# Two-layer network of token mixers, cross-attention, gated FFN and RMS norms

A Trainium2 kernel in raw Bass for eight cores, and a series of changes to it. Each change is traced through the code, then its result is given.

Each of eight cores runs six phases over two halves of its 2,048 tokens, with activations held as eight 128-row tiles per 512-token block. `Prog.add` records each operation on one engine stream, derives its dependencies from the `Slot` objects declared as reads and writes, and keeps a function that `emit` calls later to issue the instruction behind its semaphore waits. A norm squares its tiles on the Scalar engine, sums them with ones matmuls in a reserved PSUM bank, obtains the reciprocal root with `Ln` and `Exp`, and scales on the Vector engine. Norm steps are queued in `dq` and released between matmul groups. Buffers of different phases share SBUF from `u0`, and `phase_fence` makes the slots of a new phase wait for the accesses of the old one.

## The inputs

The reference program's inputs, by name, type and shape, before any split over the cores:

~~~text
x: float32 [2, 8192, 1024]
mem: float32 [2, 256, 1024]
g_mix: float32 [2, 1024]
g_xattn: float32 [2, 1024]
g_mem: float32 [2, 1024]
g_ffn: float32 [2, 1024]
g_final: float32 [1024]
ev_w_in: float32 [1, 1024, 2560]
ev_a_conv_w: float32 [1, 31, 512]
ev_a_conv_b: float32 [1, 512]
ev_a_ln_g: float32 [1, 512]
ev_a_ln_b: float32 [1, 512]
ev_b_conv_w: float32 [1, 3, 512]
ev_b_conv_b: float32 [1, 512]
ev_w_out: float32 [1, 1024, 1024]
od_w_in: float32 [1, 1024, 2048]
od_c_ln_g: float32 [1, 1024]
od_c_ln_b: float32 [1, 1024]
od_w_s: float32 [1, 8, 128, 128]
od_b_s: float32 [1, 8, 128]
od_w_out: float32 [1, 1024, 1024]
xa_w_q: float32 [2, 1024, 1024]
xa_w_k: float32 [2, 1024, 1024]
xa_w_v: float32 [2, 1024, 1024]
xa_w_o: float32 [2, 1024, 1024]
ffn_w_gate: float32 [2, 1024, 2816]
ffn_w_up: float32 [2, 1024, 2816]
ffn_w_down: float32 [2, 2816, 1024]
~~~

## The kernel

This version passes the check below. Parts that the changes do not touch are left out, as marked.

~~~python
import numpy as np
import concourse.bass as bass
import concourse.mybir as mybir
from concourse.bass_utils import run_bass_kernel_spmd
F32 = mybir.dt.float32
BF16 = mybir.dt.bfloat16
AF = mybir.ActivationFunctionType
ALU = mybir.AluOpType
NCORES = 8
D = 1024
KC = 8
SEQ = 8192
TCORE = 2048
TH = 1024
NHALF = 2
TT = 512
NTT = TH // TT
HALO = 16
XROWS = TH + 2 * HALO
DFF = 2816
FC = DFF // 128
NMEM = 256
NS = 8
WSLOT = 2048
RMS_EPS = 1e-6
LN_EPS = 1e-5
SB_BASE = 16512
SB_LIMIT = 229376
V_GMIX, V_GXA, V_GMEM, V_GFFN, V_GFIN = 0, 16, 32, 48, 64
V_LAG, V_LAB, V_CBW, V_CBB, V_LCG, V_LCB, NV = 72, 76, 80, 92, 96, 104, 112
NPH = 8
CPB = 128 // NPH
NG = 512 // CPB
ML = TH // NPH
ME = ML + 4
NSH = 5
NWM = 4
class Slot:
    __slots__ = ("name", "w", "r")
    def __init__(self, name):
        self.name = name
        self.w = None
        self.r = {}
def _flat(x):
    if isinstance(x, Slot):
        return [x]
    return [s for y in x for s in _flat(y)]
class Op:
    __slots__ = ("eng", "fn", "deps", "idx", "need_inc", "dma", "dma_val")
class Ring:
    def __init__(self, items):
        self.items = items
        self.i = 0
    def next(self):
        it = self.items[self.i % len(self.items)]
        self.i += 1
        return it
class Prog:
    ENGS = ("pe", "act", "dve", "pool", "sp")
    def __init__(self):
        self.streams = {e: [] for e in self.ENGS}
        self.dma_cnt = {}
        self.final_dma = set()
    def add(self, eng, fn, reads=(), writes=(), dma=None):
        o = Op()
        o.eng, o.fn, o.dma, o.need_inc, o.idx, o.dma_val = eng, fn, dma, False, None, None
        reads, writes = _flat(reads), _flat(writes)
        deps = {}
        for s in reads:
            if s.w is not None:
                deps[id(s.w)] = s.w
        for s in writes:
            if s.w is not None:
                deps[id(s.w)] = s.w
            for r in s.r.values():
                deps[id(r)] = r
        for s in reads:
            s.r[eng if dma is None else ("dma", id(o))] = o
        for s in writes:
            s.w = o
            s.r = {}
        deps.pop(id(o), None)
        o.deps = []
        for d in deps.values():
            if d.dma is None and dma is None and d.eng == "pe" and eng == "pe":
                continue
            o.deps.append(d)
            if d.dma is None:
                d.need_inc = True
        if dma is not None:
            self.dma_cnt[dma] = self.dma_cnt.get(dma, 0) + 16
            o.dma_val = self.dma_cnt[dma]
        self.streams[eng].append(o)
        return o
    EPOCH = 500
    def assign(self):
        neps = {}
        for e in self.ENGS:
            c = 0
            for o in self.streams[e]:
                if o.dma is None and o.need_inc:
                    o.idx = (c // self.EPOCH, c % self.EPOCH + 1)
                    c += 1
            neps[e] = (c + self.EPOCH - 1) // self.EPOCH
        return neps
    def emit(self, nc, block, esem, dsem):
        def make(name):
            ops = self.streams[name]
            def body(e):
                waited = {}
                for o in ops:
                    need = {}
                    for d in o.deps:
                        if d.dma is not None:
                            key, val, h = ("d", d.dma), d.dma_val, dsem[d.dma]
                        else:
                            key, val, h = ("e", d.eng, d.idx[0]), d.idx[1], esem[(d.eng, d.idx[0])]
                        if need.get(key, (0, None))[0] < val:
                            need[key] = (val, h)
                    for key, (val, h) in need.items():
                        if key[0] == "e":
                            later = [k for k in waited if k[0] == "e" and k[1] == key[1] and k[2] > key[2]]
                            if later:
                                continue
                        if waited.get(key, 0) < val:
                            e.wait_ge(h, val)
                            waited[key] = val
                    ins = o.fn(e)
                    if o.dma is not None:
                        ins.then_inc(dsem[o.dma], 16)
                    elif o.need_inc:
                        ins.then_inc(esem[(name, o.idx[0])], 1)
                if name == "sp":
                    for nm in sorted(self.final_dma):
                        e.wait_ge(dsem[nm], self.dma_cnt[nm])
            return body
        block.tensor(make("pe"))
        block.scalar(make("act"))
        block.vector(make("dve"))
        block.gpsimd(make("pool"))
        block.sync(make("sp"))
class Buf:
    __slots__ = ("t", "slot", "dma")
    def __init__(self, t, slot, dma=None):
        self.t = t
        self.slot = slot
        self.dma = dma
class Builder:
    def __init__(self):
        self.nc = bass.Bass("TRN2", target_bir_lowering=False)
        self.P = Prog()
        self.off = SB_BASE
        self.bank_i = 0
        self.ws_i = 0
        self.dq = []
        self.tickc = 0
        self.tick_n = 2
        self.reserved = set()
        self.diag_done = False
        self.xb = {}
        self._declare_dram()
        self._alloc()
    def sb(self, name, shape, dtype):
        sz = 4 if dtype == F32 else 2
        n = 1
        for s in shape[1:]:
            n *= s
        off = (self.off + 31) // 32 * 32
        t = self.nc.alloc_sbuf_tensor_at(name, list(shape), dtype, offset=off)
        self.off = off + n * sz
        assert self.off <= SB_LIMIT, (name, self.off)
        return t
    def _declare_dram(self):
        nc = self.nc
        def din(name, shape):
            return nc.dram_tensor(name, list(shape), F32, kind="ExternalInput").ap()
        self.x_in = din("x_in", [NHALF * NTT, KC // 2, 128, 2 * TT])
        self.xh_in = din("xh_in", [NHALF, 128, KC * 2 * HALO])
        self.mem = din("mem", [128, KC * NMEM])
        self.vecs = din("vecs", [128, NV])
        self.lnc = din("lnc", [2, D])
        self.convw = din("convw", [128, NG * NSH * NPH])
        self.aD = nc.dram_tensor("aD", [2, NPH, 128, 2 * ME], BF16, kind="Internal").ap()
        self.od_w_s = din("od_w_s", [128, 8, 128])
        self.ev_w_in = din("ev_w_in", [D * 2560])
        self.ev_w_out = din("ev_w_out", [D * D])
        self.od_w_in = din("od_w_in", [D * 2048])
        self.od_w_out = din("od_w_out", [D * D])
        self.xa_w = {n: din("xa_w_" + n, [2, D * D]) for n in "qkvo"}
        self.ffn_w_gate = din("ffn_w_gate", [2, D * DFF])
        self.ffn_w_up = din("ffn_w_up", [2, D * DFF])
        self.ffn_w_down = din("ffn_w_down", [2, DFF * D])
        self.out = nc.dram_tensor("out", [NHALF * NTT, KC // 2, 128, 2 * TT], F32, kind="ExternalOutput").ap()
    def _alloc(self):
        nc = self.nc
        S = Slot
        self.hb = [self.sb(f"hT{i}", [128, KC, TT], F32) for i in range(4)]
        self.hb_s = [[S(f"hT{i}_{k}") for k in range(KC)] for i in range(4)]
        h_end, self.off = self.off, self.off - 2 * KC * TT * 4
# ... lines 200 to 202 left out
        self.off = h_end
        self.nT = self.sb("nT", [128, KC, TH], BF16)
        self.nT_s = [[S(f"nT{k}_{t}") for t in range(NTT)] for k in range(KC)]
        self.hTh = self.sb("hTh", [128, KC, 2 * HALO], F32)
        self.hTh_s = [S(f"hTh{k}") for k in range(KC)]
# ... lines 208 to 210 left out
        self.ident_s = S("ident")
        self.ones = self.sb("ones", [128, 128], BF16)
        self.ones_s = S("ones")
        self.vec = self.sb("vec", [128, NV], F32)
        self.vec_s = S("vec")
# ... lines 216 to 222 left out
        SD = nc.vector.BN_STATS_DIM
# ... lines 224 to 233 left out
        self.wbuf_s = [S(f"wbuf{i}") for i in range(NS)]
        self.sqr = Ring([Buf(self.sb(f"sq{i}", [128, TT], BF16), S(f"sq{i}")) for i in range(4)])
        self.rsr = Ring([Buf(self.sb(f"rs{i}", [128, TT], F32), S(f"rs{i}")) for i in range(2)])
        self.t32 = Ring([Buf(self.sb(f"t32_{i}", [128, TT], F32), S(f"t32_{i}")) for i in range(4)])
        self.memnT = self.sb("memnT", [128, 2, KC, NMEM], BF16)
        self.memnT_s = [S("memnT0"), S("memnT1")]
# ... lines 240 to 257 left out
        self.off = a1
        self.yB = self.sb("yB", [128, 4, TH], BF16)
        self.yB_s = [[S(f"yB{k}_{t}") for t in range(NTT)] for k in range(4)]
        self.off = a2
        self.mst = self.sb("mst", [128, KC, NMEM], F32)
        self.mst_s = S("mst")
        self.off = a2
        self.b_ext = self.sb("b_ext", [128, 4, XROWS], BF16)
# ... lines 266 to 271 left out
        self.yA = self.sb("yA", [128, 4, NPH, ML], BF16)
        self.yA_s = [[S(f"yA{k}")] * NTT for k in range(4)]
        assert self.off <= a3
        self.off = a3
        u_end = self.off
        self.off = u0
        self.y = self.sb("y", [128, KC, TH], BF16)
        self.y_s = [[S(f"y{k}_{t}") for t in range(NTT)] for k in range(KC)]
        self.v_ln = self.sb("v_ln", [128, 8, D], BF16)
        self.v_ln_s = [S(f"v_ln{c}") for c in range(8)]
        u_end = max(u_end, self.off)
        self.off = u0
        self.vg4 = self.sb("vg4", [128, 4, D], F32)
        self.vg4_s = [S(f"vg4_{c}") for c in range(4)]
        self.off = u0
        self.qT = self.sb("qT", [128, KC, TH], BF16)
        self.qT_s = [[S(f"qT{k}_{t}") for t in range(NTT)] for k in range(KC)]
        self.oT = self.sb("oT", [128, KC, TH], BF16)
        self.oT_s = [[S(f"oT{k}_{t}") for t in range(NTT)] for k in range(KC)]
        self.pT = Ring([Buf(self.sb(f"pT{i}", [128, 2, TT], BF16), S(f"pT{i}")) for i in range(2)])
        self.kT = self.sb("kT", [128, KC, NMEM], BF16)
        self.kT_s = [S(f"kT{m}") for m in range(KC)]
        self.vv = self.sb("vv", [128, 2, D], BF16)
        self.vv_s = [S(f"vv{m}") for m in range(2)]
        u_end = max(u_end, self.off)
        self.off = u0
        self.hid = self.sb("hid", [128, FC, TH], BF16)
        self.hid_s = [[S(f"hid{f}_{t}") for t in range(NTT)] for f in range(FC)]
        u_end = max(u_end, self.off)
        self.off = u_end
        self.union_slot = S("union")
        self.ps = [nc.alloc_psum_tensor(f"ps{i}", [128, TT], F32) for i in range(8)]
        self.ps_s = [S(f"ps{i}") for i in range(8)]
    def bank(self):
        for _ in range(16):
            b = self.bank_i % 8
            self.bank_i += 1
            if b in self.reserved:
                continue
            sl = self.ps_s[b]
            if sl.w is not None and not sl.r:
                continue
            return b
        raise RuntimeError("no free PSUM bank")
    def push(self, key, fn, lag=2):
        self.dq.append((fn, key, self.tickc + lag))
    def tick(self, n=None):
        self.tickc += 1
        n = self.tick_n if n is None else n
        while n > 0 and self.dq and self.dq[0][2] <= self.tickc:
            self.dq.pop(0)[0]()
            n -= 1
    def want(self, key):
        while any(e[1] == key for e in self.dq):
            self.dq.pop(0)[0]()
    def flush(self, keep=None):
        kept = []
        while self.dq:
            e = self.dq.pop(0)
            if keep is not None and e[1] == keep:
                kept.append(e)
            else:
                e[0]()
        self.dq = kept + self.dq
    def norm_job(self, key, src_k, src_s, n, gcol, dst_k, dst_s):
        P = self.P
        st = {"b": None, "cnt": 0, "r": None}
        def sq(k):
            if st["b"] is None:
                st["b"] = self.bank()
                self.reserved.add(st["b"])
            b = st["b"]
            ps = self.ps[b]
            first, last = st["cnt"] == 0, st["cnt"] == KC - 1
            st["cnt"] += 1
            q = self.sqr.next()
            P.add("act", lambda e: e.activation(out=q.t[:, 0:n], in_=src_k(k), func=AF.Square),
                  reads=[src_s[k]], writes=[q.slot])
            P.add("pe", lambda e: e.matmul(ps[:, 0:n], lhsT=self.ones[:, :], rhs=q.t[:, 0:n], start=first, stop=last),
                  reads=[q.slot, self.ones_s], writes=[self.ps_s[b]])
        def rstd():
            assert st["cnt"] == KC
            st["r"] = self.rstd_bc(st["b"], n, 1.0 / D, RMS_EPS)
            self.reserved.discard(st["b"])
        def scale(k):
            r = st["r"]
            P.add("dve", lambda e: e.scalar_tensor_tensor(out=dst_k(k), in0=src_k(k),
                                                          scalar=self.vec[:, gcol + k:gcol + k + 1],
                                                          in1=r.t[:, 0:n], op0=ALU.mult, op1=ALU.mult),
                  reads=[src_s[k], r.slot, self.vec_s], writes=[dst_s[k]])
        class J:
            pass
        j = J()
        j.key, j.sq, j.rstd, j.scale, j.st = key, sq, rstd, scale, st
        def scale_with(other, k):
            st["r"] = other.st["r"]
            scale(k)
        j.scale_with = scale_with
        return j
    def push_finish(self, j, lag):
        self.push(j.key, j.rstd, lag)
        for k in range(0, KC, 2):
            self.push(j.key, lambda k=k: (j.scale(k), j.scale(k + 1)), lag)
    def main_job(self, h, tt, gcol):
        hb, hs = self.htile(h, tt)
        sl = slice(tt * TT, (tt + 1) * TT)
        return self.norm_job(("n", tt), lambda k: hb[:, k, :], hs, TT,
                             gcol, lambda k: self.nT[:, k, sl], [self.nT_s[k][tt] for k in range(KC)])
    def final_job(self, h, tt):
        hb, hs = self.htile(h, tt)
        return self.norm_job(("f", tt), lambda k: hb[:, k, :], hs, TT, V_GFIN, lambda k: hb[:, k, :], hs)
    def htile(self, h, tt):
        i = 2 * h + tt
        return self.hb[i], self.hb_s[i]
    def push_final(self, j, h, tt):
        self.push(j.key, j.rstd, 1)
        hb, hs = self.htile(h, tt)
        def piece(k):
            j.scale(k)
            j.scale(k + 1)
            self.P.add("sp", lambda e: e.dma_start(
                out=self.out[NTT * h + tt, k // 2], in_=hb[:, k:k + 2, :].rearrange("p k c -> p (k c)")), reads=[hs[k], hs[k + 1]], dma=f"os{k // 2}_{h}{tt}")
            self.P.final_dma.add(f"os{k // 2}_{h}{tt}")
        for k in range(0, KC, 2):
            self.push(j.key, lambda k=k: piece(k), 1)
    def union_switch(self, new_slots):
        pass
    def mm_group(self, b, pairs, n, reads, split=None, kreads=None):
        ps = self.ps[b]
        out = ps[:, 0:n] if split is None else ps[:, 0:n].rearrange("p (a b) -> p a b", a=split)
        np_ = len(pairs)
        for i, (l, r) in enumerate(pairs):
            self.P.add("pe", lambda e, i=i, l=l, r=r: e.matmul(out, lhsT=l, rhs=r, start=(i == 0), stop=(i == np_ - 1)),
                       reads=reads if kreads is None else [reads, kreads[i]], writes=[self.ps_s[b]])
        self.tick()
    def ld(self, w2d, c0, cw, kc, after=()):
        n = 1 if kc * cw <= WSLOT else 2
        if self.ws_i % n:
            self.ws_i += 1
        i = self.ws_i % NS
        self.ws_i += n
        assert kc * cw <= n * WSLOT
        view = self.wbuf[:, i * WSLOT:i * WSLOT + kc * cw].rearrange("p (k c) -> p k c", c=cw)
        rows = kc * 128
        src = w2d[c0 * rows:(c0 + cw) * rows].rearrange("(p x) -> p x", p=128)
        dst = self.wbuf[:, i * WSLOT:i * WSLOT + kc * cw]
        slots = self.wbuf_s[i:i + n]
        self.P.add("pool", lambda e: e.dma_start(out=dst, in_=src), reads=after, writes=slots, dma=f"w{i}")
        return view, slots
    def rstd_bc(self, b, n, scale, eps, extra_sub=None):
        ps = self.ps[b]
        t = self.t32.next()
        if extra_sub is not None:
            self.P.add("dve", lambda e: e.tensor_scalar(out=t.t[:, 0:n], in0=ps[:, 0:n], scalar1=scale, scalar2=eps,
                                                        op0=ALU.mult, op1=ALU.add),
                       reads=[self.ps_s[b]], writes=[t.slot])
            self.P.add("dve", lambda e: e.tensor_tensor(out=t.t[:, 0:n], in0=t.t[:, 0:n], in1=extra_sub.t[:, 0:n],
                                                        op=ALU.subtract),
                       reads=[t.slot, extra_sub.slot], writes=[t.slot])
            self.P.add("act", lambda e: e.activation(out=t.t[:, 0:n], in_=t.t[:, 0:n], func=AF.Ln),
                       reads=[t.slot], writes=[t.slot])
        else:
            ec = 0 if eps == RMS_EPS else 1
            self.P.add("act", lambda e: e.activation(out=t.t[:, 0:n], in_=ps[:, 0:n], func=AF.Ln, scale=scale,
                                                     bias=self.epsc[:, ec:ec + 1]),
                       reads=[self.ps_s[b], self.epsc_s], writes=[t.slot])
        r = self.rsr.next()
        self.P.add("act", lambda e: e.activation(out=r.t[:, 0:n], in_=t.t[:, 0:n], func=AF.Exp, scale=-0.5),
                   reads=[t.slot], writes=[r.slot])
        return r
    def rsqrt_small(self, src, dst, tmp, scale, eps):
        ec = 0 if eps == RMS_EPS else 1
        self.P.add("act", lambda e: e.activation(out=tmp, in_=src, func=AF.Ln, scale=scale,
                                                 bias=self.epsc[:, ec:ec + 1]),
                   reads=[self.small_s, self.epsc_s], writes=[self.small_s])
        self.P.add("act", lambda e: e.activation(out=dst, in_=tmp, func=AF.Exp, scale=-0.5),
                   reads=[self.small_s], writes=[self.small_s])
    def linear(self, slab, slab_s, mloc, kc, rhs_k, rhs_s, n, split=None, korder=None):
        b = self.bank()
        ks = list(range(kc)) if korder is None else korder
        rhs_s = list(rhs_s)
        pairs = [(slab[:, k, mloc * 128:(mloc + 1) * 128], rhs_k(i)) for i, k in enumerate(ks)]
        if len(rhs_s) == kc:
            self.mm_group(b, pairs, n, reads=[slab_s], split=split, kreads=rhs_s)
        else:
            self.mm_group(b, pairs, n, reads=[slab_s] + rhs_s, split=split)
        return b
    def tok(self, t):
        return lambda k, tt: t[:, k, tt * TT:(tt + 1) * TT]
    def residual_add(self, b, m, tt, phased=False):
        hb, hs = self.htile(self.h, tt)
        h, ps = hb[:, m, :], self.ps[b][:, :]
        if phased:
            h = h.rearrange("p (m q) -> p m q", q=NPH)
            ps = ps.rearrange("p (q m) -> p m q", q=NPH)
        self.P.add("dve", lambda e: e.tensor_tensor(out=h, in0=h, in1=ps, op=ALU.add),
                   reads=[self.ps_s[b], hs[m]], writes=[hs[m]])
    def proj_residual(self, w2d, src, src_s, kc, final=False, phased=False, slabs=None, korder=None):
        h = self.h
        jobs = [self.final_job(h, tt) for tt in range(NTT)] if final else None
        def block(slab, ss, s_, cw, tt):
            for ml in range(cw // 128):
                m = s_ * (cw // 128) + ml
                b = self.linear(slab, ss, ml, kc, lambda k: src(k, tt),
                                self.flat([src_s[k][tt] for k in range(kc)]), TT, split=NPH if phased else None,
                                korder=korder)
                self.residual_add(b, m, tt, phased)
                if final:
                    j = jobs[tt]
                    self.push(j.key, lambda j=j, m=m: j.sq(m), 1)
                    if m == KC - 1:
                        self.push_final(j, h, tt)
        if kc == KC:
# ... lines 485 to 487 left out
            block(sl0[0], sl0[1], 0, 512, 1)
            block(sl1[0], sl1[1], 1, 512, 1)
        else:
            for s_ in range(D // 128):
                slab, ss = self.ld(w2d, s_ * 128, 128, kc)
                for tt in range(NTT):
                    block(slab, ss, s_, 128, tt)
    def setup(self):
        P = self.P
        nc = self.nc
        P.add("sp", lambda e: e.dma_start(out=self.vec[:, :], in_=self.vecs), writes=[self.vec_s], dma="vec")
        P.add("pool", lambda e: e.memset(self.ident[:, :], 0.0), writes=[self.ident_s])
        P.add("pool", lambda e: e.affine_select(out=self.ident[:, :], in_=self.ident[:, :], pattern=[[-1, 128]],
                                                compare_op=ALU.not_equal, fill=1.0, base=0, channel_multiplier=1),
              reads=[self.ident_s], writes=[self.ident_s])
        P.add("pool", lambda e: e.memset(self.ones[:, :], 1.0), writes=[self.ones_s])
        P.add("pool", lambda e: e.memset(self.epsc[:, 0:1], RMS_EPS), writes=[self.epsc_s])
        P.add("dve", lambda e: e.tensor_reduce(out=self.mask32[:, :], in_=self.ident[:, :].rearrange(
            "p (a b) -> p b a", b=CPB), axis=mybir.AxisListType.X, op=ALU.add),
            reads=[self.ident_s], writes=[self.mask_s])
        P.add("dve", lambda e: e.tensor_copy(out=self.mask[:, :], in_=self.mask32[:, :]), reads=[self.mask_s],
              writes=[self.mask_s])
        P.add("pool", lambda e: e.memset(self.epsc[:, 1:2], LN_EPS), reads=[self.epsc_s], writes=[self.epsc_s])
    def mem_dma(self):
        self.P.add("sp", lambda e: e.dma_start(out=self.mst[:, :, :].rearrange("p k m -> p (k m)"), in_=self.mem),
                   writes=[self.mst_s], dma="mst")
    def cab_dma(self):
        self.P.add("sp", lambda e: e.dma_start(out=self.cab[:, :], in_=self.lnc[1, 0:512].partition_broadcast(128)),
                   writes=[self.cab_s], dma="cab")
    def ws_dma(self):
        P = self.P
        P.add("sp", lambda e: e.dma_start(out=self.sgb[:, :, :].rearrange("p g q -> p (g q)"),
                                          in_=self.lnc[0, :].partition_broadcast(128)),
              writes=[self.sgb_s], dma="sgb")
        P.add("pool", lambda e: e.dma_start(out=self.w_sT[:, :, :], in_=self.od_w_s), writes=[self.w_sT_s],
              dma="w_s")
    def setup_ws(self, half):
        P = self.P
        b2 = self.bank()
        ps2 = self.ps[b2]
        P.add("pe", lambda e: e.matmul(ps2[:, :], lhsT=self.ones[:, :], rhs=self.w_sT[:, half * 4:(half + 1) * 4, :],
                                       start=True, stop=True),
              reads=[self.w_sT_s, self.ones_s], writes=[self.ps_s[b2]])
        for gl in range(4):
            g = half * 4 + gl
            P.add("dve", lambda e, g=g, gl=gl: e.scalar_tensor_tensor(
                out=self.sgb[:, g, :], in0=ps2[:, gl * 128:(gl + 1) * 128],
                scalar=self.vec[:, V_LCB + g:V_LCB + g + 1], in1=self.sgb[:, g, :], op0=ALU.mult, op1=ALU.add),
                reads=[self.ps_s[b2], self.vec_s, self.sgb_s], writes=[self.sgb_s])
    def wm_of(self, i, first):
        return (self.wmx[i - NWM], self.wmx_s[i - NWM]) if first and i >= NWM else (self.wm[i % NWM], self.wm_s[i % NWM])
    def build_wm(self, i, first, eng="pool"):
        w, ws = self.wm_of(i, first)
        for gl in range(4):
            c0 = (i * 4 + gl) * NSH * NPH
            self.P.add(eng, lambda e, gl=gl, c0=c0: e.tensor_tensor(
                out=w[:, gl, :, :].rearrange("p d (q c) -> p (d q) c", c=CPB),
                in0=self.mask[:, :].unsqueeze(1).to_broadcast([128, NSH * NPH, CPB]),
                in1=self.wt[:, c0:c0 + NSH * NPH].unsqueeze(2).to_broadcast([128, NSH * NPH, CPB]), op=ALU.mult),
                reads=[self.mask_s, self.wt_s], writes=[ws])
    def setup_diag(self):
        P = self.P
        for j in range(4):
            P.add("pool", lambda e, j=j: e.tensor_tensor(
                out=self.diagB[:, j, :, :],
                in0=self.ident[:, :].unsqueeze(1).to_broadcast([128, 3, 128]),
                in1=self.vec[:, V_CBW + j * 3:V_CBW + (j + 1) * 3].unsqueeze(2).to_broadcast([128, 3, 128]),
                op=ALU.mult), reads=[self.ident_s, self.vec_s], writes=[self.diagB_s])
    def setup_mem(self):
        ms = [self.mst_s] * KC
        jobs = [self.norm_job("setup", lambda k: self.mst[:, k, :], ms, NMEM, V_GMEM + l * 8,
                              lambda k, l=l: self.memnT[:, l, k, :], [self.memnT_s[l]] * KC) for l in range(2)]
        j0, j1 = jobs
        for k in range(KC):
            self.push("setup", lambda k=k: j0.sq(k), 6)
        self.push("setup", j0.rstd, 6)
        for k in range(KC):
            self.push("setup", lambda k=k: (j0.scale(k), j1.scale_with(j0, k)), 6)
    def x_dma(self, h, tt, after=()):
        hb, hs = self.htile(h, tt)
        for k in range(0, KC, 2):
            self.P.add("sp", lambda e, k=k: e.dma_start(
                out=hb[:, k:k + 2, :].rearrange("p k c -> p (k c)"), in_=self.x_in[NTT * h + tt, k // 2]),
                reads=after, writes=[hs[k], hs[k + 1]], dma=f"x{k // 2}_{h}{tt}")
    GCOL = {"l0": V_GMIX, "xa0": V_GXA, "ff0": V_GFFN, "l1": V_GMIX + 8, "xa1": V_GXA + 8, "ff1": V_GFFN + 8}
    ORDER = ["l0", "xa0", "ff0", "l1", "xa1", "ff1"]
    def next_norms(self):
        if self.h == 0:
            name, h = self.phase, 1
        elif self.phase == "ff1":
            return
        else:
            name, h = self.ORDER[self.ORDER.index(self.phase) + 1], 0
        self.load_x(h, 0, self.GCOL[name])
        if name == "l0":
            self.load_halo()
        self.load_x(h, 1, self.GCOL[name])
    def halo_dma(self, h):
        self.P.add("sp", lambda e: e.dma_start(
            out=self.hTh[:, :, :].rearrange("p k c -> p (k c)"), in_=self.xh_in[h]),
            writes=self.hTh_s, dma="xh")
    def load_x(self, h, tt, gcol=V_GMIX):
        j = self.main_job(h, tt, gcol)
        for k in range(KC):
            self.push(j.key, lambda k=k: j.sq(k), 1)
        self.push_finish(j, 1)
    def load_halo(self):
        jh = self.norm_job("halo", lambda k: self.hTh[:, k, :], self.hTh_s, 2 * HALO, V_GMIX,
                           lambda k: self.nTh[:, k, :], self.nTh_s)
        for k in range(KC):
            self.push("halo", lambda k=k: jh.sq(k), 1)
        self.push_finish(jh, 1)
    def l0_mixer(self):
        P = self.P
        W = self.ev_w_in
        tiles = [(0, TT), (-1, 2 * HALO), (1, TT)]
        def rhs_of(tt):
            if tt >= 0:
                self.want(("n", tt))
                sl = slice(tt * TT, (tt + 1) * TT)
                return (lambda k: self.nT[:, k, sl]), [self.nT_s[k][tt] for k in range(KC)]
            self.want("halo")
            return (lambda k: self.nTh[:, k, :]), self.nTh_s
# ... lines 611 to 659 left out
        SD = self.nc.vector.BN_STATS_DIM
# ... lines 661 to 681 left out
                def fn(e, ps=ps, x=x, w=w):
                    ins = None
                    for gl in range(4):
                        for d in range(NSH):
                            ins = e.matmul(ps[:, gl * ML:(gl + 1) * ML],
                                           lhsT=self.aP[:, u, 4 * (x % 2) + gl, x // 2, d:d + ML],
                                           rhs=w[:, gl, d, :], start=(d == 0), stop=(d == NSH - 1))
                    return ins
# ... lines 690 to 727 left out
        def norm(q):
            P.add("dve", lambda e: e.tensor_scalar(
                out=self.ac[:, q, :], in0=self.ac[:, q, :], scalar1=lsm[:, 2 * q:2 * q + 1],
                scalar2=lsm[:, 24 + q:25 + q], op0=ALU.subtract, op1=ALU.mult),
                reads=[self.ac_s, self.lsm_s], writes=[self.acn_s[q]])
# ... lines 733 to 735 left out
            def fn(e):
                ins = None
                for i in range(4):
                    ins = e.transpose(ps[:, i * ML:(i + 1) * ML], self.ac[:, 4 * hq + i, j * 128:(j + 1) * 128],
                                      self.ident[:, :])
                return ins
# ... lines 742 to 778 left out
        def yk(k, tt):
            if k < 4:
                return self.ph(self.yB[:, k, :].rearrange("p (q m) -> p q m", q=NPH), tt)
            k -= 4
            return self.ph(self.yA[:, k, :, :], tt)
        self.proj_residual(self.ev_w_out, yk, self.yB_s + self.yA_s, KC, phased=True, slabs=wo,
                           korder=[4, 5, 6, 7, 0, 1, 2, 3])
    def ph(self, t, tt):
        w = TT // NPH
        return t[:, :, tt * w:(tt + 1) * w]
    def shuffle_in(self, u):
        P = self.P
        P.add("sp", lambda e: e.dma_start(out=self.aD[u].rearrange("p c x -> c p x"),
                                          in_=self.a_ext[:, u, :, :, :].rearrange("p q j m -> p q (j m)")),
              reads=[self.a_ext_s[u]], writes=[self.aD_s[u]], dma=f"aw{u}")
        P.add("sp", lambda e: e.dma_start(out=self.aP[:, u, :, :, :].rearrange("p g j m -> p (g j m)"),
                                          in_=self.aD[u].rearrange("p (c g) x -> (p c) (g x)", g=8)),
              reads=[self.aD_s[u]], writes=[self.aP_s[u]], dma=f"ar{u}")
    def l1_mixer(self):
        P = self.P
        W = self.od_w_in
        sv = [self.ld(W, 1024 + s * 512, 512, KC) for s in range(2)]
        su = [self.ld(W, s * 512, 512, KC) for s in range(2)]
        SD = self.nc.vector.BN_STATS_DIM
# ... lines 803 to 842 left out
                def fn(e, ps=ps, tt=tt, g=g):
                    ins = None
                    for cc in range(4):
                        c = tt * 4 + cc
                        ins = e.matmul(ps[:, cc * 128:(cc + 1) * 128], lhsT=self.v_ln[:, c, g * 128:(g + 1) * 128],
                                       rhs=self.w_sT[:, g, :], start=True, stop=True)
                    return ins
# ... lines 850 to 869 left out
    def xattn(self, l):
        P = self.P
# ... lines 872 to 920 left out
        def stage_b(i):
# ... lines 922 to 933 left out
            for oc in range(2):
# ... lines 935 to 938 left out
                P.add("dve", lambda e, b=b, oc=oc: e.tensor_tensor(
                    out=self.oT[:, 2 * hh + oc, sl], in0=self.ps[b][:, :], in1=rs.t[:, :], op=ALU.mult),
                    reads=[self.ps_s[b], rs.slot], writes=[self.oT_s[2 * hh + oc][tt]])
        stage_a(0)
# ... lines 943 to 948 left out
    def ffn(self, l):
        P = self.P
        wg, wu, wd = self.ffn_w_gate[l], self.ffn_w_up[l], self.ffn_w_down[l]
        for s in range(6):
            cw = min(512, DFF - s * 512)
            sg, sg_s = self.ld(wg, s * 512, cw, KC)
            su, su_s = self.ld(wu, s * 512, cw, KC)
            for tt in range(NTT):
                self.want(("n", tt))
                sl = slice(tt * TT, (tt + 1) * TT)
                for fl in range(cw // 128):
                    f = s * 4 + fl
                    rk = (lambda k, sl=sl: self.nT[:, k, sl])
                    rs = [self.nT_s[k][tt] for k in range(KC)]
                    bg = self.linear(sg, sg_s, fl, KC, rk, rs, TT)
                    bu = self.linear(su, su_s, fl, KC, rk, rs, TT)
                    t = self.t32.next()
                    P.add("act", lambda e, t=t, bg=bg: e.activation(out=t.t[:, :], in_=self.ps[bg][:, :], func=AF.Silu),
                          reads=[self.ps_s[bg]], writes=[t.slot])
                    P.add("dve", lambda e, t=t, bu=bu, f=f, sl=sl: e.tensor_tensor(
                        out=self.hid[:, f, sl], in0=self.ps[bu][:, :], in1=t.t[:, :], op=ALU.mult),
                        reads=[self.ps_s[bu], t.slot], writes=[self.hid_s[f][tt]])
        self.next_norms()
        self.proj_residual(wd, self.tok(self.hid), self.hid_s, FC, final=(l == 1 and self.h == 1))
    def phase_fence(self, old_slots, new_slots):
        ws = []
        rs = {}
        for s in old_slots:
            if s.w is not None:
                ws.append(s.w)
            for k, r in s.r.items():
                rs[(k, id(r))] = r
        for n in new_slots:
            for w in ws:
                n.r[("fw", id(w))] = w
            for k, r in rs.items():
                n.r[("fr",) + k] = r
    def flat(self, *groups):
        out = []
        for g in groups:
            if isinstance(g, Slot):
                out.append(g)
            else:
                for x in g:
                    out.extend(self.flat(x))
        return out
    def build(self):
        nc = self.nc
        S_l0 = self.flat(self.a_ext_s, self.b_ext_s, self.yA_s, self.yB_s, self.ac_s, self.acn_s, self.aP_s, self.wm_s,
                         self.mst_s)
        S_l1 = self.flat(self.v_ln_s, self.vg4_s, self.y_s)
        S_xa = self.flat(self.qT_s, self.oT_s, [b.slot for b in self.pT.items], self.kT_s, self.vv_s)
        S_ff = self.flat(self.hid_s)
        slots = {"l0": S_l0, "xa0": S_xa, "ff0": S_ff, "l1": S_l1, "xa1": S_xa, "ff1": S_ff}
        self.setup()
        self.x_dma(0, 0)
        self.halo_dma(0)
        self.x_dma(0, 1)
        self.cab_dma()
        self.load_x(0, 0)
        self.load_halo()
        self.load_x(0, 1)
        prev = S_l0
        for name in self.ORDER:
            if name != "l0":
                self.phase_fence(prev, slots[name])
            prev = slots[name]
            for h in range(NHALF):
                self.phase, self.h = name, h
                if name == "l0":
                    self.l0_mixer()
                elif name == "l1":
                    self.l1_mixer()
                elif name.startswith("xa"):
                    self.xattn(int(name[2]))
                else:
                    if name == "ff1" and h == 1:
                        for tt in range(NTT):
                            j = self.final_job(0, tt)
                            for k in range(KC):
                                self.push(j.key, lambda j=j, k=k: j.sq(k), 0)
                            self.push_final(j, 0, tt)
                    if name == "ff0" and h == 0:
                        self.ws_dma()
                        for i in range(2):
                            self.push("setup", lambda i=i: self.setup_ws(i), 24)
                    self.ffn(int(name[2]))
        self.flush()
        assert not self.reserved, self.reserved
        dma_names = sorted(self.P.dma_cnt.keys())
        from contextlib import ExitStack
        with ExitStack() as st:
            neps = self.P.assign()
            esem = {(e, i): st.enter_context(nc.semaphore(f"s_{e}{i}")) for e in Prog.ENGS for i in range(neps[e])}
            dsem = {n: st.enter_context(nc.semaphore("d_" + n)) for n in dma_names}
            block = st.enter_context(nc.Block())
            self.P.emit(nc, block, esem, dsem)
        return nc
_CACHE = {}
def _get_program():
    if "nc" not in _CACHE:
        _CACHE["nc"] = Builder().build()
    return _CACHE["nc"]
def _fm(v):
    v = np.asarray(v, np.float32)
    return np.ascontiguousarray(v.reshape(-1, 128).T)
def _slabs(w, widths):
    out, c = [], 0
    for cw in widths:
        out.append(w[:, c:c + cw].reshape(-1, 128, cw).transpose(1, 0, 2).reshape(-1))
        c += cw
    assert c == w.shape[1]
    return np.concatenate(out)
def _host_inputs(inp):
    f = lambda a: np.ascontiguousarray(np.asarray(a, np.float32))
    x = f(inp["x"])
    mem = f(inp["mem"])
    vec = np.zeros((128, NV), np.float32)
    for i in range(2):
# ... lines 1068 to 1070 left out
        vec[:, V_GFFN + i * 8:V_GFFN + (i + 1) * 8] = _fm(inp["g_ffn"][i])
    vec[:, V_GFIN:V_GFIN + 8] = _fm(inp["g_final"])
    caw = np.asarray(inp["ev_a_conv_w"], np.float32)[0]
    cbw = np.asarray(inp["ev_b_conv_w"], np.float32)[0]
# ... lines 1075 to 1124 left out
def kernel(**inputs):
    nc = _get_program()
    in_maps = _host_inputs(inputs)
    res = run_bass_kernel_spmd(nc, in_maps, core_ids=list(range(NCORES)))
    out = np.empty((2, SEQ, D), np.float32)
    for c in range(NCORES):
        b, s0 = c // 4, (c % 4) * TCORE
        o = np.asarray(res.results[c]["out"]).reshape(NHALF * NTT, KC // 2, 128, 2, TT)
        out[b, s0:s0 + TCORE] = o.transpose(0, 4, 1, 3, 2).reshape(TCORE, D)
    return out
~~~

## The check

Each version is built for the chip and then run in the instruction-level simulator with its race detector on. The run must end, and the outputs must be finite and agree with the reference within bounds. A version can fail by a data race (a PSUM bank conflict among them), a semaphore race, a deadlock, NaN or inf, wrong values, a read of memory that it has not written, or a refusal by the build. The simulator fills memory that was never written with NaN and refuses most reads of bytes that still belong to an earlier tile.

## Change 1, to the kernel above

~~~diff
--- before.py
+++ after.py
@@ -158,6 +158,7 @@
         self.reserved = set()
         self.diag_done = False
         self.xb = {}
+        self.phase = ""
         self._declare_dram()
         self._alloc()
     def sb(self, name, shape, dtype):
@@ -297,6 +298,8 @@
         self.off = u0
         self.hid = self.sb("hid", [128, FC, TH], BF16)
         self.hid_s = [[S(f"hid{f}_{t}") for t in range(NTT)] for f in range(FC)]
+        self.sqf = Ring([Buf(self.sb(f"sqf{i}", [128, TT], F32), S(f"sqf{i}")) for i in range(2)])
+        self.sqa = Ring([Buf(self.sb(f"sqa{i}", [128, TT], F32), S(f"sqa{i}")) for i in range(2)])
         u_end = max(u_end, self.off)
         self.off = u_end
         self.union_slot = S("union")
@@ -333,22 +336,33 @@
             else:
                 e[0]()
         self.dq = kept + self.dq
-    def norm_job(self, key, src_k, src_s, n, gcol, dst_k, dst_s):
+    def norm_job(self, key, src_k, src_s, n, gcol, dst_k, dst_s, group=1):
         P = self.P
-        st = {"b": None, "cnt": 0, "r": None}
-        def sq(k):
+        st = {"b": None, "cnt": 0, "r": None, "acc": None}
+        def ones_mm(q, first, last):
             if st["b"] is None:
                 st["b"] = self.bank()
                 self.reserved.add(st["b"])
             b = st["b"]
-            ps = self.ps[b]
-            first, last = st["cnt"] == 0, st["cnt"] == KC - 1
+            P.add("pe", lambda e: e.matmul(self.ps[b][:, 0:n], lhsT=self.ones[:, :], rhs=q.t[:, 0:n], start=first,
+                                           stop=last), reads=[q.slot, self.ones_s], writes=[self.ps_s[b]])
+        def sq(k):
             st["cnt"] += 1
-            q = self.sqr.next()
+            ring = self.sqr if group == 1 else self.sqa if k % group == 0 else self.sqf
+            q = ring.next()
             P.add("act", lambda e: e.activation(out=q.t[:, 0:n], in_=src_k(k), func=AF.Square),
                   reads=[src_s[k]], writes=[q.slot])
-            P.add("pe", lambda e: e.matmul(ps[:, 0:n], lhsT=self.ones[:, :], rhs=q.t[:, 0:n], start=first, stop=last),
-                  reads=[q.slot, self.ones_s], writes=[self.ps_s[b]])
+            i = k % group
+            if i == 0:
+                st["acc"] = q
+            else:
+                a = st["acc"]
+                o = self.sqr.next() if i == group - 1 else a
+                P.add("dve", lambda e: e.tensor_tensor(out=o.t[:, 0:n], in0=a.t[:, 0:n], in1=q.t[:, 0:n], op=ALU.add),
+                      reads=[a.slot, q.slot], writes=[o.slot])
+                q = o
+            if i == group - 1:
+                ones_mm(q, k == group - 1, k == KC - 1)
         def rstd():
             assert st["cnt"] == KC
             st["r"] = self.rstd_bc(st["b"], n, 1.0 / D, RMS_EPS)
@@ -376,10 +390,13 @@
         hb, hs = self.htile(h, tt)
         sl = slice(tt * TT, (tt + 1) * TT)
         return self.norm_job(("n", tt), lambda k: hb[:, k, :], hs, TT,
-                             gcol, lambda k: self.nT[:, k, sl], [self.nT_s[k][tt] for k in range(KC)])
+                             gcol, lambda k: self.nT[:, k, sl], [self.nT_s[k][tt] for k in range(KC)], self.group())
     def final_job(self, h, tt):
         hb, hs = self.htile(h, tt)
-        return self.norm_job(("f", tt), lambda k: hb[:, k, :], hs, TT, V_GFIN, lambda k: hb[:, k, :], hs)
+        return self.norm_job(("f", tt), lambda k: hb[:, k, :], hs, TT, V_GFIN, lambda k: hb[:, k, :], hs,
+                             1 if (h, tt) == (NHALF - 1, NTT - 1) else self.group())
+    def group(self):
+        return {"f": 8, "x": 2, "l": 2}[self.phase[0]] if self.phase not in ("", "l0") else 1
     def htile(self, h, tt):
         i = 2 * h + tt
         return self.hb[i], self.hb_s[i]
@@ -1012,6 +1029,8 @@
         for name in self.ORDER:
             if name != "l0":
                 self.phase_fence(prev, slots[name])
+            if name == "xa0":
+                self.phase_fence(prev, [b.slot for b in self.sqf.items + self.sqa.items])
             prev = slots[name]
             for h in range(NHALF):
                 self.phase, self.h = name, h
~~~

The change adds fp32 rings `sqf` and `sqa` behind `hid` and lets `norm_job` sum the squares of a group of 2 or 8 tiles on the Vector engine before one ones matmul. Two things are to be checked: whether the bytes of `sqf` and `sqa` are ordered after every earlier user of them, and whether each lambda in `sq` uses, when emitted, the buffer whose slot its `P.add` declared.

`hid` takes 22 × 1,024 × 2 = 45,056 bytes from `u0`. The cross-attention buffers take the same 45,056 bytes from the same start, and `y` with `v_ln` 32,768, so only `l0` buffers can share bytes with `sqf` and `sqa`. `group()` returns 1 until `xa0`, and before that phase records anything `phase_fence` puts the writers and readers of `S_l0` into all four slots. That place holds.

`P.add` stores a lambda, and `emit` calls `o.fn(e)` after `sq` has returned. Both lambdas read the local `q`, which `q = o` has rebound by then. In an `ff0` norm of group 8, `sq(0)` squares into `sqa0`. `sq(1)` takes `sqf0` and declares its slot, then sets `o` to `a`, so its Square is emitted with `sqa0` as output.

Its waits come from the slot of `sqf0` and the input tile, none from `sq(0)`. The Trainium skill's page "ScalarE: Activation LUTs" says that back-to-back ACTIVATEs overlap, so queue order does not separate the two writes of `sqa0`. They race, before the add that would also read `sqa0` as both inputs.

Verdict: it fails with a data race.

Result: the version failed with a data race.

~~~text
RaceCondition: Single-core race (core 0)
WRITE(sqa0_103) without proper synchronization with prior op WRITE(sqa0_103) which is Activation instruction #367, but this WRITE is only synchronized with Activation instructions through #362.
Prior Instruction I-10643 : ACT Activation out=[dt.float32@sqa0_103_set:[[512, 128], [1, 512]]] in=[dt.float32@hT2_45_set:[[4096, 128], [1, 512]], 0, 1, 0] func=ActivationFunctionType.Square  update:S[s_act0]++1
Current Instruction I-10644 : ACT Activation out=[dt.float32@sqa0_103_set:[[512, 128], [1, 512]]] in=[dt.float32@hT2_45_set+512:[[4096, 128], [1, 512]], 0, 1, 0] func=ActivationFunctionType.Square  update:S[s_act0]++1
~~~

## Change 2, to the kernel above

~~~diff
--- before.py
+++ after.py
@@ -158,6 +158,7 @@
         self.reserved = set()
         self.diag_done = False
         self.xb = {}
+        self.phase = ""
         self._declare_dram()
         self._alloc()
     def sb(self, name, shape, dtype):
@@ -297,6 +298,7 @@
         self.off = u0
         self.hid = self.sb("hid", [128, FC, TH], BF16)
         self.hid_s = [[S(f"hid{f}_{t}") for t in range(NTT)] for f in range(FC)]
+        self.sqf = Ring([Buf(self.sb(f"sqf{i}", [128, TT], F32), S(f"sqf{i}")) for i in range(4)])
         u_end = max(u_end, self.off)
         self.off = u_end
         self.union_slot = S("union")
@@ -333,22 +335,34 @@
             else:
                 e[0]()
         self.dq = kept + self.dq
-    def norm_job(self, key, src_k, src_s, n, gcol, dst_k, dst_s):
+    def norm_job(self, key, src_k, src_s, n, gcol, dst_k, dst_s, group=1):
         P = self.P
-        st = {"b": None, "cnt": 0, "r": None}
-        def sq(k):
+        st = {"b": None, "cnt": 0, "r": None, "acc": None}
+        def ones_mm(q, first, last):
             if st["b"] is None:
                 st["b"] = self.bank()
                 self.reserved.add(st["b"])
             b = st["b"]
-            ps = self.ps[b]
-            first, last = st["cnt"] == 0, st["cnt"] == KC - 1
+            P.add("pe", lambda e: e.matmul(self.ps[b][:, 0:n], lhsT=self.ones[:, :], rhs=q.t[:, 0:n], start=first,
+                                           stop=last), reads=[q.slot, self.ones_s], writes=[self.ps_s[b]])
+        def sq(k):
             st["cnt"] += 1
-            q = self.sqr.next()
+            ring = self.sqr if group == 1 else self.sqf
+            q = ring.next()
             P.add("act", lambda e: e.activation(out=q.t[:, 0:n], in_=src_k(k), func=AF.Square),
                   reads=[src_s[k]], writes=[q.slot])
-            P.add("pe", lambda e: e.matmul(ps[:, 0:n], lhsT=self.ones[:, :], rhs=q.t[:, 0:n], start=first, stop=last),
-                  reads=[q.slot, self.ones_s], writes=[self.ps_s[b]])
+            i = k % group
+            r = q
+            if i == 0:
+                st["acc"] = q
+            else:
+                a = st["acc"]
+                o = self.sqr.next() if i == group - 1 else a
+                P.add("dve", lambda e: e.tensor_tensor(out=o.t[:, 0:n], in0=a.t[:, 0:n], in1=q.t[:, 0:n], op=ALU.add),
+                      reads=[a.slot, q.slot], writes=[o.slot])
+                q = o
+            if i == group - 1:
+                ones_mm(q, k == group - 1, k == KC - 1)
         def rstd():
             assert st["cnt"] == KC
             st["r"] = self.rstd_bc(st["b"], n, 1.0 / D, RMS_EPS)
@@ -376,10 +390,13 @@
         hb, hs = self.htile(h, tt)
         sl = slice(tt * TT, (tt + 1) * TT)
         return self.norm_job(("n", tt), lambda k: hb[:, k, :], hs, TT,
-                             gcol, lambda k: self.nT[:, k, sl], [self.nT_s[k][tt] for k in range(KC)])
+                             gcol, lambda k: self.nT[:, k, sl], [self.nT_s[k][tt] for k in range(KC)], self.group())
     def final_job(self, h, tt):
         hb, hs = self.htile(h, tt)
-        return self.norm_job(("f", tt), lambda k: hb[:, k, :], hs, TT, V_GFIN, lambda k: hb[:, k, :], hs)
+        return self.norm_job(("f", tt), lambda k: hb[:, k, :], hs, TT, V_GFIN, lambda k: hb[:, k, :], hs,
+                             1 if (h, tt) == (NHALF - 1, NTT - 1) else self.group())
+    def group(self):
+        return {"f": 8, "x": 2, "l": 2}[self.phase[0]] if self.phase not in ("", "l0") else 1
     def htile(self, h, tt):
         i = 2 * h + tt
         return self.hb[i], self.hb_s[i]
@@ -1012,6 +1029,8 @@
         for name in self.ORDER:
             if name != "l0":
                 self.phase_fence(prev, slots[name])
+            if name == "xa0":
+                self.phase_fence(prev, [b.slot for b in self.sqf.items])
             prev = slots[name]
             for h in range(NHALF):
                 self.phase, self.h = name, h
~~~

The change gives `norm_job` a four-buffer fp32 ring `sqf` and sums the squares of a group of 2 or 8 tiles on the Vector engine before one ones matmul. Two things are to be checked: whether the buffer in `st["acc"]` keeps its partial sum until the group's last add, and whether `q` in the Square and add lambdas names at emission the buffer declared in `P.add`.

A group of 8 opens in `sq(0)`, which stores its buffer in `st["acc"]`, and `sqf` has four buffers. Norms of group 2 take eight buffers each, so the first norm of group 8, in `ff0`, starts at `sqf0`. Calls 1 to 3 take `sqf1` to `sqf3`, and call 4 is handed `sqf0` again, the live partial sum. This place fails for group 8, though only at k = 4.

The second place is reached at k = 1. `P.add` stores lambdas that `emit` calls after `sq` has returned, and `q` is one local that `q = o` rebinds. `sq(1)` declares `writes=[q.slot]` for `sqf1`. Then `o` becomes `a`, which is `sqf0`, and the Square is emitted writing `sqf0`.

The slot of `sqf1` gives no dependency on the Square of `sq(0)`, so no wait stands between two Activation writes of `sqf0`. The Trainium skill's page "ScalarE: Activation LUTs" states that back-to-back ACTIVATEs overlap. This data race comes three squares before the ring's reuse of `sqf0`.

Verdict: it fails with a data race.

Result: the version failed with a data race.

~~~text
RaceCondition: Single-core race (core 0)
WRITE(sqf0_101) without proper synchronization with prior op WRITE(sqf0_101) which is Activation instruction #367, but this WRITE is only synchronized with Activation instructions through #362.
Prior Instruction I-10643 : ACT Activation out=[dt.float32@sqf0_101_set:[[512, 128], [1, 512]]] in=[dt.float32@hT2_45_set:[[4096, 128], [1, 512]], 0, 1, 0] func=ActivationFunctionType.Square  update:S[s_act0]++1
Current Instruction I-10644 : ACT Activation out=[dt.float32@sqf0_101_set:[[512, 128], [1, 512]]] in=[dt.float32@hT2_45_set+512:[[4096, 128], [1, 512]], 0, 1, 0] func=ActivationFunctionType.Square  update:S[s_act0]++1
~~~

## Change 3, to the kernel above

~~~diff
--- before.py
+++ after.py
@@ -158,6 +158,7 @@
         self.reserved = set()
         self.diag_done = False
         self.xb = {}
+        self.phase = ""
         self._declare_dram()
         self._alloc()
     def sb(self, name, shape, dtype):
@@ -297,6 +298,8 @@
         self.off = u0
         self.hid = self.sb("hid", [128, FC, TH], BF16)
         self.hid_s = [[S(f"hid{f}_{t}") for t in range(NTT)] for f in range(FC)]
+        self.sqf = Ring([Buf(self.sb(f"sqf{i}", [128, TT], F32), S(f"sqf{i}")) for i in range(2)])
+        self.sqa = Ring([Buf(self.sb(f"sqa{i}", [128, TT], F32), S(f"sqa{i}")) for i in range(2)])
         u_end = max(u_end, self.off)
         self.off = u_end
         self.union_slot = S("union")
@@ -333,22 +336,34 @@
             else:
                 e[0]()
         self.dq = kept + self.dq
-    def norm_job(self, key, src_k, src_s, n, gcol, dst_k, dst_s):
+    def norm_job(self, key, src_k, src_s, n, gcol, dst_k, dst_s, group=1):
         P = self.P
-        st = {"b": None, "cnt": 0, "r": None}
-        def sq(k):
+        st = {"b": None, "cnt": 0, "r": None, "acc": None}
+        def ones_mm(q, first, last):
             if st["b"] is None:
                 st["b"] = self.bank()
                 self.reserved.add(st["b"])
             b = st["b"]
-            ps = self.ps[b]
-            first, last = st["cnt"] == 0, st["cnt"] == KC - 1
+            P.add("pe", lambda e: e.matmul(self.ps[b][:, 0:n], lhsT=self.ones[:, :], rhs=q.t[:, 0:n], start=first,
+                                           stop=last), reads=[q.slot, self.ones_s], writes=[self.ps_s[b]])
+        def sq(k):
             st["cnt"] += 1
-            q = self.sqr.next()
+            ring = self.sqr if group == 1 else self.sqa if k % group == 0 else self.sqf
+            q = ring.next()
             P.add("act", lambda e: e.activation(out=q.t[:, 0:n], in_=src_k(k), func=AF.Square),
                   reads=[src_s[k]], writes=[q.slot])
-            P.add("pe", lambda e: e.matmul(ps[:, 0:n], lhsT=self.ones[:, :], rhs=q.t[:, 0:n], start=first, stop=last),
-                  reads=[q.slot, self.ones_s], writes=[self.ps_s[b]])
+            i = k % group
+            r = q
+            if i == 0:
+                st["acc"] = q
+            else:
+                a = st["acc"]
+                o = self.sqr.next() if i == group - 1 else a
+                P.add("dve", lambda e: e.tensor_tensor(out=o.t[:, 0:n], in0=a.t[:, 0:n], in1=q.t[:, 0:n], op=ALU.add),
+                      reads=[a.slot, q.slot], writes=[o.slot])
+                r = o
+            if i == group - 1:
+                ones_mm(r, k == group - 1, k == KC - 1)
         def rstd():
             assert st["cnt"] == KC
             st["r"] = self.rstd_bc(st["b"], n, 1.0 / D, RMS_EPS)
@@ -376,10 +391,13 @@
         hb, hs = self.htile(h, tt)
         sl = slice(tt * TT, (tt + 1) * TT)
         return self.norm_job(("n", tt), lambda k: hb[:, k, :], hs, TT,
-                             gcol, lambda k: self.nT[:, k, sl], [self.nT_s[k][tt] for k in range(KC)])
+                             gcol, lambda k: self.nT[:, k, sl], [self.nT_s[k][tt] for k in range(KC)], self.group())
     def final_job(self, h, tt):
         hb, hs = self.htile(h, tt)
-        return self.norm_job(("f", tt), lambda k: hb[:, k, :], hs, TT, V_GFIN, lambda k: hb[:, k, :], hs)
+        return self.norm_job(("f", tt), lambda k: hb[:, k, :], hs, TT, V_GFIN, lambda k: hb[:, k, :], hs,
+                             1 if (h, tt) == (NHALF - 1, NTT - 1) else self.group())
+    def group(self):
+        return {"f": 8, "x": 2, "l": 2}[self.phase[0]] if self.phase not in ("", "l0") else 1
     def htile(self, h, tt):
         i = 2 * h + tt
         return self.hb[i], self.hb_s[i]
@@ -1012,6 +1030,8 @@
         for name in self.ORDER:
             if name != "l0":
                 self.phase_fence(prev, slots[name])
+            if name == "xa0":
+                self.phase_fence(prev, [b.slot for b in self.sqf.items + self.sqa.items])
             prev = slots[name]
             for h in range(NHALF):
                 self.phase, self.h = name, h
~~~

The change sums squares in groups of 2 or 8 on the Vector engine before one ones matmul, with group-opening squares in `sqa`, later ones in `sqf`, and the result passed as `r`. Two things are to be checked: whether each `sqa` buffer keeps its partial sum until its group's last add while norm jobs interleave, and whether `phase_fence` orders `sqf` and `sqa` after all earlier users of their bytes.

`sq` takes an `sqa` buffer only when `k % group == 0`. In a group of 8 that is once per norm, in a group of 2 four times, each closed by the next `sq`. `tick` and `want` pop `dq` from its front, and `load_x`, like the loop in `build` for the final norms of half 0, pushes eight `sq` entries before any other norm's. Only the last `proj_residual` alternates two norms, and there `(NHALF - 1, NTT - 1)` gets group 1 and uses `sqr`. So one group is open at a time. A later Square into the same `sqa` buffer waits through its slot for the last add. `q`, `a` and `o` are never rebound, so each lambda emits the declared buffer.

`hid` and the cross-attention buffers both take 45,056 bytes from the same start, and `y` with `v_ln` 32,768. Only `l0` buffers can share bytes with the rings behind `hid`. On entry to `xa0`, `prev` is `S_l0`, and the fence copies its writers and readers into all four slots. `group()` returns 1 before that, so the first write of each buffer carries those waits.

Verdict: it passes the check.

Result: the version passed the check.

## Change 4, on top of change 3

This one passes the check and is taken as given; later changes start from it.

~~~diff
--- before.py
+++ after.py
@@ -1031,7 +1031,7 @@
             if name != "l0":
                 self.phase_fence(prev, slots[name])
             if name == "xa0":
-                self.phase_fence(prev, [b.slot for b in self.sqf.items + self.sqa.items])
+                self.phase_fence(prev, [b.slot for b in self.sqf.items])
             prev = slots[name]
             for h in range(NHALF):
                 self.phase, self.h = name, h
~~~

## Change 5, on top of change 4

~~~diff
--- before.py
+++ after.py
@@ -348,12 +348,11 @@
                                            stop=last), reads=[q.slot, self.ones_s], writes=[self.ps_s[b]])
         def sq(k):
             st["cnt"] += 1
-            ring = self.sqr if group == 1 else self.sqa if k % group == 0 else self.sqf
+            ring = self.sqr if group == 1 else self.sqf
             q = ring.next()
             P.add("act", lambda e: e.activation(out=q.t[:, 0:n], in_=src_k(k), func=AF.Square),
                   reads=[src_s[k]], writes=[q.slot])
             i = k % group
-            r = q
             if i == 0:
                 st["acc"] = q
             else:
@@ -361,9 +360,9 @@
                 o = self.sqr.next() if i == group - 1 else a
                 P.add("dve", lambda e: e.tensor_tensor(out=o.t[:, 0:n], in0=a.t[:, 0:n], in1=q.t[:, 0:n], op=ALU.add),
                       reads=[a.slot, q.slot], writes=[o.slot])
-                r = o
+                q = o
             if i == group - 1:
-                ones_mm(r, k == group - 1, k == KC - 1)
+                ones_mm(q, k == group - 1, k == KC - 1)
         def rstd():
             assert st["cnt"] == KC
             st["r"] = self.rstd_bc(st["b"], n, 1.0 / D, RMS_EPS)
~~~

The change takes all squares of a grouped norm from the two-buffer ring `sqf` and rebinds `q` to the add's output where `r` was used. Two things are to be checked: whether the Square and add lambdas in `sq` still refer at emission to the buffer just taken from the ring, and whether `st["acc"]` keeps its partial sum through a group of 8.

`P.add` keeps each lambda until `emit` calls `o.fn(e)`, after `sq` has returned, and both the Square and the add lambda read the local `q`. Grouped norms before `ff0` take eight buffers each from the ring of two, so the first norm of group 8 starts at `sqf0`. `sq(0)` squares into `sqf0` and stores it in `st["acc"]`. `sq(1)` takes `sqf1`, declares that slot, sets `o` to `a` and then runs `q = o`. Its Square is therefore emitted with `sqf0` as output.

The slot of `sqf1` yields no dependency on the first Square, and the input tile's slot yields none either. The Trainium skill's page "ScalarE: Activation LUTs" gives an overlap between back-to-back ACTIVATEs, so the two writes of `sqf0` are unordered: a data race at k = 1.

The second place fails as well. With two buffers, `sq(2)` is handed `sqf0`, the buffer in `st["acc"]`, while six adds of its group are still to come. That reuse lies one square later, so the race is met first.

Verdict: it fails with a data race.

Result: the version failed with a data race.

~~~text
RaceCondition: Single-core race (core 0)
WRITE(sqf0_101) without proper synchronization with prior op WRITE(sqf0_101) which is Activation instruction #367, but this WRITE is only synchronized with Activation instructions through #362.
Prior Instruction I-10653 : ACT Activation out=[dt.float32@sqf0_101_set:[[512, 128], [1, 512]]] in=[dt.float32@hT2_45_set:[[4096, 128], [1, 512]], 0, 1, 0] func=ActivationFunctionType.Square  update:S[s_act0]++1
Current Instruction I-10654 : ACT Activation out=[dt.float32@sqf0_101_set:[[512, 128], [1, 512]]] in=[dt.float32@hT2_45_set+512:[[4096, 128], [1, 512]], 0, 1, 0] func=ActivationFunctionType.Square  update:S[s_act0]++1
~~~
